# A change to a kernel

A Trainium2 kernel in Tile for eight cores. Each change is traced through the code before it is run; then its result is given, and at the end why.

## The inputs

From the reference program:

~~~python
D_MODEL = 1024
BATCH = 1
SEQ = 1024
DEPTH = 1
MIX_WIDTH = D_MODEL
GLA_WIDTH = MIX_WIDTH // 2
POOL_WIDTH = MIX_WIDTH - GLA_WIDTH
GLA_HEADS = 4
GLA_DV = GLA_WIDTH // GLA_HEADS
GLA_DK = GLA_DV // 2
GLA_KEY_WIDTH = GLA_HEADS * GLA_DK
GLA_GATE_RANK = 16
GLA_TAU = 16.0
GLA_CHUNK = 64
POOL_WINDOWS = (2, 4, 8, 16)
POOL_GROUPS = len(POOL_WINDOWS)
POOL_GROUP_WIDTH = POOL_WIDTH // POOL_GROUPS
PEER_HEADS = 8
PEER_NKEYS = 128
PEER_EXPERTS = PEER_NKEYS * PEER_NKEYS
PEER_QDIM = 256
PEER_HALF = PEER_QDIM // 2
PEER_TOPK = 16
PEER_TOKEN_BLOCK = 128
N_MOD = 6
EPS = 1e-6
IN_SIZES = (GLA_KEY_WIDTH, GLA_KEY_WIDTH, GLA_WIDTH, GLA_WIDTH, GLA_GATE_RANK, GLA_GATE_RANK, POOL_WIDTH)
IN_COLS = sum(IN_SIZES)
IN_SPLITS = tuple(int(s) for s in np.cumsum(IN_SIZES)[:-1])
kernel_name = "hybrid_gla_pool_peer_encoder_layer"
_drawn_inputs = setup_float32
def setup_float32(seed: int = 0) -> dict:
    key = jax.random.key(0)
    ks = jax.random.split(key, 24)
    L, D = DEPTH, D_MODEL
    f32 = jnp.float32
    def nrm(k, shape, scale):
        return jax.random.normal(k, shape, f32) * scale
    def gain(k, shape):
        return 1.0 + 0.01 * jax.random.normal(k, shape, f32)
    return {
        "x": jax.random.normal(ks[0], (BATCH, SEQ, D), f32),
        "c": jax.random.normal(ks[1], (BATCH, D), f32),
        "w_mod": nrm(ks[2], (L, D, N_MOD * D), 0.5 * D ** -0.5),
        "b_mod": nrm(ks[3], (L, N_MOD * D), 0.01),
        "g_pre_mix": gain(ks[4], (L, D)),
        "g_post_mix": gain(ks[5], (L, D)),
        "w_in": nrm(ks[6], (L, D, IN_COLS), D ** -0.5),
        "w_alpha_f": nrm(ks[7], (L, GLA_GATE_RANK, GLA_KEY_WIDTH), GLA_GATE_RANK ** -0.5),
        "b_alpha_f": nrm(ks[8], (L, GLA_KEY_WIDTH), 0.01),
        "w_alpha_b": nrm(ks[9], (L, GLA_GATE_RANK, GLA_KEY_WIDTH), GLA_GATE_RANK ** -0.5),
        "b_alpha_b": nrm(ks[10], (L, GLA_KEY_WIDTH), 0.01),
        "g_gla_head": gain(ks[11], (L, GLA_WIDTH)),
        "w_pool": nrm(ks[12], (L, POOL_GROUPS, POOL_GROUP_WIDTH, POOL_GROUP_WIDTH), POOL_GROUP_WIDTH ** -0.5),
        "pool_scale": gain(ks[13], (L, POOL_WIDTH)),
        "w_out": nrm(ks[14], (L, MIX_WIDTH, D), MIX_WIDTH ** -0.5),
        "g_pre_ffn": gain(ks[15], (L, D)),
        "g_post_ffn": gain(ks[16], (L, D)),
        "w_peer_q": nrm(ks[17], (L, D, PEER_HEADS * PEER_QDIM), D ** -0.5),
        "peer_sub_keys": nrm(ks[18], (L, PEER_HEADS, 2, PEER_NKEYS, PEER_HALF), PEER_HALF ** -0.5),
        "peer_u": nrm(ks[19], (L, PEER_EXPERTS, D), D ** -0.5),
        "peer_v": nrm(ks[20], (L, PEER_EXPERTS, D), PEER_HEADS ** -0.5),
    }
def setup_float32(seed=0):
    import zlib
    import numpy as np
    out = dict(_drawn_inputs(seed))
    spreads = {}
    factors = {'g_pre_mix': 2.835,
     'g_post_mix': 3.119,
     'b_alpha_f': 7.443,
     'b_alpha_b': 6.528,
     'g_gla_head': 4.303,
     'pool_scale': 3.539,
     'g_post_ffn': 8.0}
    for name, (base, spread) in spreads.items():
        noise = np.random.default_rng([zlib.crc32(name.encode()), seed]).standard_normal(out[name].shape)
        drawn = base * np.exp(spread * noise) if base else spread * noise
        out[name] = jnp.asarray(drawn.astype(out[name].dtype))
    for name, factor in factors.items():
        out[name] = (out[name] * factor).astype(out[name].dtype)
    return out
def setup_inputs():
    return {k: jnp.asarray(v).astype(jnp.bfloat16) for k, v in setup_float32(0).items()}
~~~

## The kernel

This version passes the check below. Parts that the changes do not touch are left out, as marked.

~~~python
import numpy as np
import concourse.bass as bass
from concourse import mybir
from concourse.kernels.custom_comms.mesh import (
    tile_mesh_allgather_device,
    tile_mesh_alltoall_device,
    tile_mesh_reducescatter_device,
)
A = mybir.AluOpType
AF = mybir.ActivationFunctionType
X = mybir.AxisListType.X
BF = mybir.dt.bfloat16
F32 = mybir.dt.float32
I32 = mybir.dt.int32
RG = [list(range(8))]
EPS = 1e-6
# ... lines 17 to 25 left out
def _bands():
    S = 1024
    out = np.zeros((4, 128, 5, 128), np.float32)
    for g, w in enumerate((2, 4, 8, 16)):
        full = np.zeros((S, S), np.float64)
        for t in range(S):
            lo, hi = max(t - w // 2, 0), min(t + w // 2, S)
            full[lo:hi, t] += 1.0 / (hi - lo)
            full[t, t] -= 1.0
        blk = lambda a, b: full[a * 128:(a + 1) * 128, b * 128:(b + 1) * 128]
        out[g, :, 0] = blk(0, 0)
        out[g, :, 1] = blk(3, 3)
        out[g, :, 2] = blk(7, 7)
        out[g, :, 3] = blk(2, 3)
        out[g, :, 4] = blk(4, 3)
    return out
def _gla_consts():
    j = np.arange(128)[:, None]
    i = np.arange(128)[None, :]
    same = (j // 64) == (i // 64)
    mf = 0.125 * (same & (j <= i)).astype(np.float32)
    mb = 0.125 * (same & (j > i)).astype(np.float32)
    cm = np.ones((128, 1024), np.float32)
    cm[:, ::64] = 0.0
    return np.concatenate([mf, mb, cm], axis=1)
def kernel(tc, ins, outs):
    nc = tc.nc
    V, S_, T, P, SY = nc.vector, nc.scalar, nc.tensor, nc.gpsimd, nc.sync
    out = outs[0]
    ENG = {mybir.EngineType.PE, mybir.EngineType.DVE, mybir.EngineType.Activation}
    def dbg(name, ap):
        if DEBUG:
            d = nc.dram_tensor("dbg_" + name, list(ap.shape), ap.dtype)
            nc.gpsimd.dma_start(out=d[:], in_=ap)
    pid = nc.partition_id()
# ... lines 61 to 66 stand in the diff
        ident = bp.tile([128, 128], F32, name="ident")
        identb = bp.tile([128, 128], BF, name="identb")
        onesf = bp.tile([128, 128], F32, name="onesf")
        UT = bp.tile([128, 8, 16, 128], BF, name="UT")
        vcol = bp.tile([128, 88], F32, name="vcol")
        mv = bp.tile([128, 48], F32, name="mv")
        xo = bp.tile([128, 1024], BF, name="xo")
        gs2 = bp.tile([128, 8], F32, name="gs2")
        gc = bp.tile([128, 16], F32, name="gc")
        h2hi = bp.tile([128, 8, 128], BF, name="h2hi")
# ... lines 77 to 79 left out
        x1 = bp.tile([128, 1024], F32, name="x1")
        G2 = bp.tile([128, 1024], F32, name="G2")
# ... lines 82 to 84 left out
        nh = bp.tile([128, 8], F32, name="nh")
        V.memset(nh[:], -0.5)
        V.memset(onesf[:], 1.0)
        P.affine_select(out=ident[:], in_=onesf[:], pattern=[[-1, 128]], compare_op=A.is_equal,
                        fill=0.0, base=0, channel_multiplier=1)
        V.tensor_copy(identb[:], ident[:])
        P.iota(iot[:], pattern=[[1, 128]], base=0, channel_multiplier=0)
        ps1_cm = tc.psum_pool(name="ps1", bufs=1)
        ps1 = ps1_cm.__enter__()
# ... lines 94 to 114 left out
        def vload(dst, names):
            r0 = 0
            for nm in names:
                n = ins[nm].shape[1] // 128
                SY.dma_start(out=dst[r0:r0 + n, :], in_=ins[nm][0, :].rearrange("(k p) -> k p", p=128))
                r0 += n
        xv = ins["x"][0].rearrange("(q e p) d -> p q e d", e=2, p=128)
        SY.dma_start(out=cT[:], in_=ins["c"][0, :].unsqueeze(1))
        SY.dma_start(out=wm1[:], in_=ins["w_mod"][0][:, 0:2048])
        SY.dma_start(out=xn[0][:], in_=xv[:, 0])
        SY.dma_start(out=Wc[:, :, 320:352], in_=win[:, :, 1536:1568])
        SY.dma_start(out=xn[1][:], in_=xv[:, 1])
        vload(vra, ("g_pre_mix", "b_mod"))
        SY.dma_start(out=wAb[0:16, 0:64], in_=ins["w_alpha_f"][0][:, bass.ds(hd * 64, 64)])
        SY.dma_start(out=wAb[16:32, 64:128], in_=ins["w_alpha_b"][0][:, bass.ds(hd * 64, 64)])
# ... lines 130 to 133 left out
        S_.activation(cth[:], c32[:], AF.Tanh)
        V.scalar_tensor_tensor(c32[:], cth[:], 1.0, c32[:], A.add, A.mult)
        V.tensor_copy(chl[:, 0:1], c32[:])
        V.tensor_tensor(chl[:, 1:2], c32[:], chl[:, 0:1], A.subtract)
# ... lines 138 to 140 left out
        def mod_part(wmt, o, n, dst):
            mps = ps1.tile([128, 512], F32, name="mps", tag="zn", bufs=2)
            for j in range(n):
                T.matmul(mps[:, 2 * j:2 * j + 2], wmt[:, j * 128:(j + 1) * 128], chl[:], start=True, stop=True)
            V.tensor_reduce(modp[:, o:o + n], mps[:, 0:2 * n].rearrange("p (j t) -> p j t", t=2), X, A.add)
            tile_mesh_allgather_device(tc, dst[:], modp[:, o:o + n], "R p f -> S p R f", replica_groups=RG)
        def mod_sum(src, o, n):
            V.tensor_reduce(mv[:, o:o + n], src[:].rearrange("p R f -> p f R"), X, A.add)
            V.tensor_tensor(mv[:, o:o + n], mv[:, o:o + n], vcol[:, 8 + o:8 + o + n], A.add)
# ... lines 150 to 152 left out
        junk = pz.tile([128, 1024], BF, name="junk", tag="jk")
        def x_tile(i, evac=True):
            tp = ps1.tile([128, 1024], BF, name="tp", tag="tp", bufs=2)
            xi = xn[i // 2][:, i % 2, :]
            for k in range(8):
                T.transpose(tp[:, k * 128:(k + 1) * 128], xi[:, k * 128:(k + 1) * 128], identb[:])
            if evac:
                V.tensor_copy(xT[:, :, i * 128:(i + 1) * 128], tp[:].rearrange("p (k t) -> p k t", k=8))
            S_.activation(junk[:], xi, AF.Square, accum_out=ssx[:, i:i + 1])
# ... lines 162 to 164 left out
        wat = ps1.tile([128, 1024], BF, name="wat", tag="tp", bufs=2)
        for k in range(8):
            T.transpose(wat[0:32, k * 128:(k + 1) * 128], Wc[:, k, 320:352], identb[:])
# ... lines 168 to 170 left out
        vps = ps1.tile([128, 1024], BF, name="vps", tag="tp", bufs=2)
        T.transpose(vps[:, 0:56], vra[:], identb[0:56, 0:56])
        V.tensor_copy(vcol[:, 0:56], vps[:, 0:56])
        wup = ps1.tile([128, 8, 128], F32, name="wup", tag="B", bufs=1)
# ... lines 175 to 180 left out
        SY.dma_start(out=xn[2][:], in_=xv[:, 2])
        SY.dma_start(out=xn[3][:], in_=xv[:, 3])
        SY.dma_start(out=Wc[:, :, 0:64], in_=win[:, :, bass.ds(hd * 64, 64)])
        SY.dma_start(out=Wc[:, :, 64:128], in_=win[:, :, bass.ds(hd * 64 + 256, 64)])
        SY.dma_start(out=Wc[:, :, 128:192], in_=win[:, :, bass.ds(pid * 64 + 512, 64)])
        SY.dma_start(out=Wc[:, :, 192:256], in_=win[:, :, bass.ds(pid * 64 + 1024, 64)])
        SY.dma_start(out=Wc[:, :, 256:320], in_=win[:, :, bass.ds(pid * 64 + 1568, 64)])
        SY.dma_start(out=bab[0:64, :], in_=ins["b_alpha_f"][0, bass.ds(hd * 64, 64)].unsqueeze(1))
        SY.dma_start(out=bab[64:128, :], in_=ins["b_alpha_b"][0, bass.ds(hd * 64, 64)].unsqueeze(1))
        SY.dma_start(out=wm2[:], in_=ins["w_mod"][0][:, 2048:6144])
        vload(vrb, ("g_post_mix", "g_pre_ffn", "g_post_ffn", "g_gla_head", "pool_scale"))
        SY.dma_start(out=glac[:], in_=glac_d[:, :])
        SY.dma_start(out=band[:], in_=bands_d[bass.ds(hd, 1), :, :, :].rearrange("o p a b -> (o p) a b"))
        SY.dma_start(out=xo[:], in_=ins["x"][0, bass.ds(pid * 128, 128), :])
# ... lines 195 to 260 left out
        SY.dma_start(out=wpool[:], in_=ins["w_pool"][0].rearrange("g c d -> c g d"))
        SY.dma_start(out=sk[:], in_=ins["peer_sub_keys"][0].rearrange("h s n d -> n (h s) d"))
        for q in range(2):
            SY.dma_start(out=wout[:, 4 * q:4 * q + 4, :],
# ... lines 265 to 267 left out
        def u_units(n, eng=None):
            for _ in range(n):
                if not units:
                    return
                j = units.pop(0)
                tp = ps1.tile([128, 1024], BF, name="tp", tag="tp", bufs=2)
                src = us[j // 2][:, j % 2, :] if j < 16 else sk[:, (j - 16) * 8:(j - 16) * 8 + 8, :].rearrange("p a b -> p (a b)")
                for k in range(8):
                    T.transpose(tp[:, k * 128:(k + 1) * 128], src[:, k * 128:(k + 1) * 128], identb[:])
                dst = UT[:, :, j, :] if j < 16 else skT[:, (j - 16) * 8:(j - 16) * 8 + 8, :]
                turn[0] += 1
                if eng == "A" or (eng is None and turn[0] % 2):
                    S_.activation(dst, tp[:].rearrange("p (k t) -> p k t", k=8), AF.Copy)
                else:
                    V.tensor_copy(dst, tp[:].rearrange("p (k t) -> p k t", k=8))
        zu = ps1.tile([128, 512], F32, name="zu", tag="zn", bufs=2)
        T.matmul(zu[:, 0:1], wA[:], za[:], start=True, stop=True)
        V.scalar_tensor_tensor(nba[:], zu[:, 0:1], -1.0, bab[:], A.mult, A.subtract)
        rbc = pz.tile([128, 1024], F32, name="rbc")
        for hf in range(2):
            rb = ps1.tile([128, 512], F32, name="rb", tag="zn", bufs=2)
            for i in range(4):
                T.matmul(rb[:, i * 128:(i + 1) * 128], rstdN[:, hf * 4 + i:hf * 4 + i + 1].to_broadcast([128, 128]), ident[:],
                         start=True, stop=True)
            S_.activation(rbc[:, hf * 512:(hf + 1) * 512], rb[:], AF.Copy)
        mod_part(wm2, 16, 32, mg2)
        vpb = ps1.tile([128, 1024], BF, name="vpb", tag="tp", bufs=2)
        T.transpose(vpb[:, 0:32], vrb[:], identb[0:32, 0:32])
        sp = pz.tile([128, 1024], F32, name="sp", tag="g1")
        for hf in range(2):
            sl = slice(hf * 512, (hf + 1) * 512)
            V.tensor_tensor(sp[:, sl], u[hf][:], rbc[:, sl], A.mult)
            S_.activation(sp[:, sl], sp[:, sl], AF.Softplus, scale=-1.0, bias=nba[:, 0:1])
        qk = ps1.tile([128, 1024], F32, name="qk", tag="B", bufs=1)
        for hf in range(2):
            for k in range(8):
                for hl in range(2):
                    T.matmul(qk[:, hf * 512:(hf + 1) * 512], W2[:, k, hl, 0:128], xT[:, k, hf * 512:(hf + 1) * 512],
                             start=k + hl == 0, stop=k + hl == 8)
# ... lines 307 to 309 left out
        V.tensor_tensor_scan(Bc[0:64, :], glac[0:64, 256:1280], sp[0:64, :], 0.0, A.mult, A.add)
        V.tensor_tensor_scan(Bc[64:128, ::-1], glac[64:128, 256:1280], sp[64:128, ::-1], 0.0, A.mult, A.add)
        S_.activation(eb[:, 0:1024], Bc[:], AF.Exp, scale=-1.0 / 16)
        S_.activation(enb[:], Bc[:], AF.Exp, scale=1.0 / 16)
        ZB = pz.tile([128, 192], F32, name="ZB")
        zbp = ps1.tile([128, 512], F32, name="zbp", tag="tp", bufs=2)
        for k in range(8):
            for hl in range(2):
                T.matmul(zbp[:, 0:192], shl[:, k, hl:hl + 1].to_broadcast([128, 128]), Wc[:, k, 128:320],
                         start=k + hl == 0, stop=k + hl == 8)
        S_.activation(ZB[:], zbp[:, 0:192], AF.Copy)
        zN = pz.tile([128, 8, 192], F32, name="zN")
        def z_tile(i):
            zn = ps1.tile([128, 512], F32, name="zn", tag="zn", bufs=2)
            for k in range(8):
                for hl in range(2):
                    T.matmul(zn[:, 0:192], xT[:, k, i * 128:(i + 1) * 128], W2[:, k, hl, 128:320],
                             start=k + hl == 0, stop=k + hl == 8)
            if i < 6:
                S_.activation(zN[:, i, :], zn[:, 0:192], AF.Copy, scale=rstdN[:, i:i + 1])
                P.tensor_tensor(zN[:, i, :], zN[:, i, :], ZB[:], A.add)
            else:
                V.scalar_tensor_tensor(zN[:, i, :], zn[:, 0:192], rstdN[:, i:i + 1], ZB[:], A.mult, A.add)
# ... lines 333 to 336 left out
        for dst, o in ((k2, 64), (q2, 0)):
            for hf in range(2):
                sl = slice(hf * 512, (hf + 1) * 512)
                V.tensor_tensor(dst[o:o + 64, sl], qk[o:o + 64, sl], rbc[o:o + 64, sl], A.mult)
        z_tile(0)
        S_.activation(k2[0:64, :], k2[64:128, :], AF.Copy)
        z_tile(1)
        S_.activation(q2[64:128, :], q2[0:64, :], AF.Copy)
# ... lines 345 to 351 left out
        V.scalar_tensor_tensor(k2[:], k2[:], zkd[:, 0:1], enb[:], A.add, A.mult)
        ke = pz.tile([128, 1024], F32, name="ke", tag="g1")
        V.tensor_tensor(ke[:].rearrange("p (n c) -> p n c", c=64), k2[:].rearrange("p (n c) -> p n c", c=64),
                        gam[:].unsqueeze(2).to_broadcast([128, 16, 64]), A.mult)
        V.scalar_tensor_tensor(q2[:], q2[:], zqd[:, 0:1], eb[:, 0:1024], A.add, A.mult)
# ... lines 357 to 360 left out
        V.scalar_tensor_tensor(gs2[:], mv[:, 32:40], 1.0, vcol[:, 64:72], A.add, A.mult)
        keN = pz.tile([128, 8, 128], F32, name="keN", tag="Bc")
        for hf in range(2):
            kp = ps1.tile([128, 512], F32, name="kp", tag="tp", bufs=2)
            for i in range(4):
                T.transpose(kp[:, i * 128:(i + 1) * 128], ke[:, (hf * 4 + i) * 128:(hf * 4 + i + 1) * 128], ident[:])
            S_.activation(keN[:, hf * 4:hf * 4 + 4, :].rearrange("p a b -> p (a b)"), kp[:], AF.Copy, scale=0.125)
        u_units(1, "A")
        z_tile(3)
        bandb = pz.tile([128, 2, 5, 128], BF, name="bandb", tag="Wu")
        pzb = pz.tile([128, 2, 8, 64], BF, name="pzb", tag="waT")
        P.tensor_copy(bandb[:, 0], band[:])
        P.tensor_tensor(bandb[:, 1], band[:], bandb[:, 0], A.subtract)
# ... lines 374 to 379 stand in the diff
            sf = ps1.tile([128, 4, 128], F32, name="sf", tag="tp", bufs=2)
            sb = ps1.tile([128, 4, 128], F32, name="sb", tag="tp", bufs=2)
            for i in range(4):
                sl = slice((hf * 4 + i) * 128, (hf * 4 + i + 1) * 128)
                T.matmul(sf[:, i, :], k2[0:64, sl], q2[0:64, sl], start=True, stop=True)
                T.matmul(sb[:, i, :], k2[64:128, sl], q2[64:128, sl], start=True, stop=True)
            hs = slice(hf * 4, hf * 4 + 4)
            V.tensor_tensor(sc[:, hs, :], sf[:], glac[:, None, 0:128].to_broadcast([128, 4, 128]), A.mult)
            V.tensor_tensor(t2[:, hs, :], sb[:], glac[:, None, 128:256].to_broadcast([128, 4, 128]), A.mult)
# ... lines 389 to 395 stand in the diff
        gt = ps1.tile([128, 512], F32, name="gt", tag="tp", bufs=2)
        T.transpose(gt[0:16, 0:128], gc[:], ident[:])
        gct = pz.tile([16, 128], F32, name="gct", tag="jk")
        S_.activation(gct[:], gt[0:16, 0:128], AF.Copy)
        SY.dma_start(out=gdr[:], in_=gct[:])
        SY.dma_start(out=G1[:], in_=gdr[0:8, :].flatten().unsqueeze(0).to_broadcast([128, 1024]))
        SY.dma_start(out=G2[:], in_=gdr[8:16, :].flatten().unsqueeze(0).to_broadcast([128, 1024]))
        u_units(1, "A")
        z_tile(5)
        u2_mm(4)
        u_units(1, "A")
        z_tile(6)
        scores(1)
        u2_mm(5)
        z_tile(7)
        Us = Ust[:]
        Uv = U2[:].rearrange("p e i v -> p v i e")
        Us4 = Us.rearrange("p (v i e) -> p v i e", i=8, e=2)
        V.tensor_copy(Us4[:, :, 0:6], Uv[:, :, 0:6])
        u2_mm(6)
        u2_mm(7)
        GB = pz.tile([128, 4, 1024], F32, name="GB", tag="xT")
        Sx = pz.tile([128, 1032], F32, name="Sx", tag="g2")
        th = GB[:, 2, 0:512].rearrange("p (a b) -> p a b", a=8)
        osq = GB[:, 2, 512:1024].rearrange("p (a b) -> p a b", a=8)
# ... lines 421 to 427 stand in the diff
        V.tensor_tensor_scan(Sx[64:128, 0:1024][:, ::-1], gzf[64:128, ::-1], Us[64:128, ::-1], 0.0, A.mult, A.add)
        O = ps1.tile([128, 8, 64], F32, name="O", tag="zn", bufs=2)
        for i in range(8):
            T.matmul(O[:, i, :], sc[:, i, :], zN[:, i, 0:64], start=i == 0, stop=False)
            T.matmul(O[:, i, :], t2[:, i, :], zN[:, i, 0:64], start=False, stop=False)
        payP = pz.tile([128, 8, 64], F32, name="payP", tag="jk")
        pp = ps1.tile([128, 8, 64], F32, name="pp", tag="zn", bufs=2)
# ... lines 435 to 447 left out
        S_.activation(payP[:], pp[:], AF.Copy)
        tile_mesh_alltoall_device(tc, rcvP[:], payP[:], replica_groups=RG)
        S_.activation(th, zN[:, :, 64:128], AF.Tanh, scale=0.5)
        V.scalar_tensor_tensor(th, th, 1.0, zN[:, :, 64:128], A.add, A.mult)
# ... lines 452 to 457 left out
        S_.activation(osq, O[:], AF.Square)
        V.scalar_tensor_tensor(payG[:, :, 0:64], O[:], 0.5, th, A.mult, A.mult)
        V.tensor_reduce(payG[:, :, 64], osq, X, A.add)
        tile_mesh_alltoall_device(tc, rcvG[:], payG[:], replica_groups=RG)
        pz_cm.__exit__(None, None, None)
        p2_cm = tc.sbuf_pool(name="p2", bufs=1, reuse_waits="tile")
        p2 = p2_cm.__enter__()
        wq = p2.tile([128, 8, 2048], BF, name="wq")
        us += [p2.tile([128, 2, 1024], BF, name=f"us{n}") for n in range(4, 8)]
        wqv = ins["w_peer_q"][0].rearrange("(k p) n -> p k n", p=128)
        SY.dma_start(out=wq[:, 0:1, :], in_=wqv[:, 0:1, :])
        for j2 in range(4, 8):
            u_load(j2)
        for k in range(1, 8):
            SY.dma_start(out=wq[:, k:k + 1, :], in_=wqv[:, k:k + 1, :])
        mh = p2.tile([128, 8, 128], BF, name="mh")
        ml = p2.tile([128, 8, 128], BF, name="ml")
        ph = p2.tile([128, 4, 128], BF, name="ph")
        pl = p2.tile([128, 4, 128], BF, name="pl")
        junk = p2.tile([128, 1024], BF, name="junk2")
        hp = p2.tile([128, 2, 512], F32, name="hp")
        def split(dst, src, scales):
            for f in range(4):
                if f < 2:
                    S_.activation(hp[:, dst, f * 128:(f + 1) * 128], src[0][:, f, :], AF.Copy,
# ... lines 483 to 488 left out
            V.tensor_tensor(ml[:, dst * 4:dst * 4 + 4, :].rearrange("p a b -> p (a b)"), hp[:, dst, :], d, A.subtract)
        tpl = ps1.tile([128, 4, 128], F32, name="tpl", tag="tp", bufs=2)
        for f in range(4):
            T.transpose(tpl[:, f, :], rcvP[:, 2 * f:2 * f + 2, :].rearrange("p a b -> p (a b)"), ident[:])
        S_.activation(ph[:], tpl[:], AF.Copy)
        V.tensor_tensor(pl[:], tpl[:], ph[:], A.subtract)
        yt = [ps1.tile([128, 2, 128], F32, name="yt", tag="zn", bufs=2) for _ in range(2)]
# ... lines 496 to 500 left out
        u_units(1, "A")
        mx = [ps1.tile([128, 512], F32, name=f"mx{hf}", tag=f"A{hf}", bufs=1) for hf in range(2)]
        def mix(fs, hf, start, stop):
            for hl in range(2):
                for f in fs:
                    T.matmul(mx[hf][:], (mh, ml)[hl][:, f, :], wout[:, f, hf * 512:(hf + 1) * 512],
                             start=start and f == fs[0] and hl == 0, stop=stop and f == fs[-1] and hl == 1)
        mix((4, 5, 6, 7), 0, True, False)
        rsh = p2.tile([128, 4], F32, name="rsh")
        rv = rcvG[:].rearrange("p (h e) f -> p h e f", e=2)
        onN = p2.tile([128, 4, 2, 64], F32, name="onN")
        V.tensor_tensor(rsh[:], rv[:, :, 0, 64], rv[:, :, 1, 64], A.add)
        V.tensor_scalar(rsh[:], rsh[:], 1.0 / 128, EPS, A.mult, A.add)
        P.tensor_tensor(rsh[:], rsh[:], nh[:, 0:4], A.pow)
        V.tensor_tensor(onN[:], rv[:, :, :, 0:64], rsh[:].unsqueeze(2).unsqueeze(3).to_broadcast([128, 4, 2, 64]), A.mult)
        ton = [ps1.tile([128, 2, 128], F32, name="ton", tag="zn", bufs=2) for _ in range(2)]
        for f in range(4):
            T.transpose(ton[f // 2][:, f % 2, :], onN[:, f, :, :].rearrange("p a b -> p (a b)"), ident[:])
# ... lines 519 to 521 left out
        sm = p2.tile([128, 8], F32, name="sm")
        def rstd(dst, a):
            V.tensor_tensor(dst, sm[:, a:a + 1], sm[:, a + 1:a + 2], A.add)
            V.tensor_scalar(dst, dst, 1.0 / 1024, EPS, A.mult, A.add)
            P.tensor_tensor(dst, dst, nh[:, 0:1], A.pow)
        mg = p2.tile([128, 1024], F32, name="mg")
        for hf in range(2):
            sl = slice(hf * 512, (hf + 1) * 512)
            mix((0, 1, 2, 3), hf, False, True)
            S_.activation(junk[:, sl], mx[hf][:], AF.Square, accum_out=sm[:, hf:hf + 1])
            if hf:
                rstd(sm[:, 2:3], 0)
            V.tensor_tensor(mg[:, sl], mx[hf][:], G1[:, sl], A.mult)
        u_units(2, "A")
        for hf in range(2):
            sl = slice(hf * 512, (hf + 1) * 512)
            V.scalar_tensor_tensor(x1[:, sl], mg[:, sl], sm[:, 2:3], xo[:, sl], A.mult, A.add)
            S_.activation(junk[:, sl], x1[:, sl], AF.Square, accum_out=sm[:, 4 + hf:5 + hf])
        u_units(1, "V")
        rstd(sm[:, 6:7], 4)
        u_units(3, "A")
        h2n = p2.tile([128, 1024], F32, name="h2n")
        h2lo = p2.tile([128, 8, 128], BF, name="h2lo")
        h2f = p2.tile([128, 8, 128], F32, name="h2f")
        th2s = []
        for hf in range(2):
            V.tensor_scalar(h2n[:, hf * 512:(hf + 1) * 512], x1[:, hf * 512:(hf + 1) * 512], sm[:, 6:7], None, A.mult)
            th2 = ps1.tile([128, 4, 128], F32, name="th2", tag="zn", bufs=2)
            for i in range(4):
                T.transpose(th2[:, i, :], h2n[:, (hf * 4 + i) * 128:(hf * 4 + i + 1) * 128], ident[:])
            th2s.append(th2)
            for i in range(4):
                k = hf * 4 + i
                if hf == 0:
                    S_.activation(h2hi[:, k, :], th2[:, i, :], AF.Identity, scale=gs2[:, k:k + 1], bias=mv[:, 24 + k:25 + k])
                else:
                    V.tensor_scalar(h2hi[:, k, :], th2[:, i, :], gs2[:, k:k + 1], mv[:, 24 + k:25 + k], A.mult, A.add)
        tile_mesh_allgather_device(tc, h2a[:].rearrange("p k (R t) -> p k R t", R=8), h2hi[:],
                                   "R p k t -> S p k R t", replica_groups=RG)
        for hf in range(2):
            for i in range(4):
                k = hf * 4 + i
                if hf == 0:
                    S_.activation(h2f[:, k, :], th2s[hf][:, i, :], AF.Identity, scale=gs2[:, k:k + 1], bias=mv[:, 24 + k:25 + k])
                else:
                    V.tensor_scalar(h2f[:, k, :], th2s[hf][:, i, :], gs2[:, k:k + 1], mv[:, 24 + k:25 + k], A.mult, A.add)
        del th2s, th2
        V.tensor_tensor(h2lo[:], h2f[:], h2hi[:], A.subtract)
        dbg("x1", x1[:]); dbg("h2hi", h2hi[:]); dbg("h2lo", h2lo[:])
        u_units(2, "A")
# ... lines 572 to 594 stand in the diff
            for m in range(4):
                T.matmul(spn[:, m, :], qh[:, m, :], skT[:, g * 4 + m, :], start=True, stop=False)
                T.matmul(spn[:, m, :], ql[:, m, :], skT[:, g * 4 + m, :], start=False, stop=True)
            V.scalar_tensor_tensor(sP[:, g * 4:g * 4 + 4, :], spn[:].bitcast(I32), -128,
                                   iot[:, None, :].to_broadcast([128, 4, 128]), A.bitwise_and, A.bitwise_or)
            for r in range(g * 4, g * 4 + 4):
                tmp = p2.tile([128, 128], F32, name="tmp", bufs=2)
# ... lines 602 to 611 stand in the diff
        ps1_cm.__exit__(None, None, None)
        man.__exit__(None, None, None)
        with tc.sbuf_pool(name="p3", bufs=1, reuse_waits="tile") as p3, tc.psum_pool(name="ps3", bufs=1, reuse_waits="tile") as ps3, \
                tc.sbuf_pool(name="pv", bufs=1, side="right", reuse_waits="tile") as pv, \
                tc.manual_schedule(engines=ENG):
            Vt = pv.tile([128, 16, 1024], BF, name="Vt")
            vvv = ins["peer_v"][0].rearrange("(j p) d -> p j d", p=128)
            for q in range(8):
                SY.dma_start(out=Vt[:, 2 * q:2 * q + 2, :], in_=vvv[:, 2 * q:2 * q + 2, :])
# ... lines 621 to 625 left out
            def a_blocks(n):
                for _ in range(n):
                    if not ablk:
                        return
                    hf, j = ablk.pop(0)
                    pa_ = ps3.tile([128, 4, 128], F32, name="pa_", tag="pa", bufs=4)
                    for k in range(8):
                        T.matmul(pa_[:].rearrange("p a b -> p (a b)"), UT[:, k, j, :], h2a[:, k, hf * 512:(hf + 1) * 512],
                                 start=k == 0, stop=k == 7)
                    S_.activation(Ag[:, hf * 4:hf * 4 + 4, j, :], pa_[:], AF.Gelu)
            a_blocks(8)
            with tc.sbuf_pool(name="pt", bufs=1, reuse_waits="tile") as pt:
# ... lines 638 to 644 left out
                code = pt.tile([128, 8, 50], F32, name="code")
                for dst, src in ((cand, vv), (code, ixf)):
                    o = 0
                    for a, n in ((0, 16), (1, 8), (2, 5), (3, 4), (4, 3), (5, 2), (6, 2), (7, 2)):
                        V.tensor_tensor(dst[:, :, o:o + n], src[:, :, 1, 0:n],
                                        src[:, :, 0, a:a + 1].to_broadcast([128, 8, n]), A.add)
                        o += n
                    V.tensor_tensor(dst[:, :, 42:50], src[:, :, 0, 8:16], src[:, :, 1, 0:1].to_broadcast([128, 8, 8]), A.add)
# ... lines 653 to 659 left out
                pos = pt.tile([128, 50], F32, name="pos")
                posk = pt.tile([128, 50], F32, name="posk")
                P.iota(pos[:], pattern=[[-1, 50]], base=63, channel_multiplier=0, allow_small_or_imprecise_dtypes=True)
                V.tensor_scalar(posk[:], pos[:], 16384.0, None, A.mult)
                V.tensor_tensor(code[:], code[:], posk[:, None, :].to_broadcast([128, 8, 50]), A.add)
                ex = pt.tile([128, 8, 50], F32, name="ex")
                c1 = pt.tile([128, 8, 1], F32, name="c1")
# ... lines 667 to 673 stand in the diff
                V.tensor_tensor(code[:], code[:], msk[:], A.mult)
                V.scalar_tensor_tensor(ex[:], ex[:], 0.5, pos[:, None, :].to_broadcast([128, 8, 50]), A.mult, A.add)
                V.tensor_tensor(ex[:], ex[:], msk[:], A.mult)
                kx = pt.tile([128, 8, 16], F32, name="kx")
                kg = pt.tile([128, 8, 16], F32, name="kg")
                top16(kx, code[:])
                top16(kg, ex[:])
# ... lines 681 to 691 left out
                V.tensor_tensor(kg[:], kg[:], pf[:], A.subtract)
                zs = pt.tile([128, 8], F32, name="zs")
                V.tensor_reduce(zs[:], kg[:], X, A.add)
                V.reciprocal(zs[:], zs[:])
                V.tensor_tensor(i12[:, 2, :].rearrange("p (a b) -> p a b", b=16), kg[:],
                                zs[:].unsqueeze(2).to_broadcast([128, 8, 16]), A.mult)
                ep = ps3.tile([128, 1024], BF, name="ep", tag="pg", bufs=2)
                for n in range(3):
                    T.transpose(ep[:, n * 128:(n + 1) * 128], i12[:, n, :], identb[:])
                V.tensor_copy(i1T[:], ep[:, 0:128])
# ... lines 702 to 707 stand in the diff
                def c_mul(pn, hf, jh):
                    sel = (slice(None), slice(hf * 4, hf * 4 + 4), slice(jh * 8, jh * 8 + 8))
                    a = Ag[sel + (slice(pn * 32, pn * 32 + 32),)]
                    V.tensor_tensor(a, a, Gr[pn][sel], A.mult)
                with tc.sbuf_pool(name="pg", bufs=1, reuse_waits="tile") as pg:
                    io3 = pg.tile([128, 128, CH], BF, name="io3")
                    P.iota(io3[:], pattern=[[1, 128], [0, CH]], base=0, channel_multiplier=0,
                           allow_small_or_imprecise_dtypes=True)
                    for pn in range(NP):
# ... lines 717 to 719 left out
                        Gs = pg.tile([128, 8, 16, 32], BF, name="Gs", bufs=2)
                        for q in range(32 // CH):
                            t0 = pn * 32 + q * CH
                            bsh = [128, 128, CH]
                            E1 = pg.tile(bsh, BF, name="E1", bufs=2)
                            E2 = pg.tile(bsh, BF, name="E2", bufs=2)
                            V.tensor_tensor(E1[:], io3[:], i1T[:, None, t0:t0 + CH].to_broadcast(bsh), A.is_equal)
                            V.tensor_tensor(E2[:], io3[:], i2T[:, None, t0:t0 + CH].to_broadcast(bsh), A.is_equal)
# ... lines 728 to 734 stand in the diff
                                tt = q * CH + b * 4
                                S_.activation(Gs[:].rearrange("p s j t -> p (s j) t")[:, :, tt:tt + 4],
                                              gq[:].rearrange("p t e -> p e t"), AF.Copy)
                        tile_mesh_alltoall_device(tc, Gr[pn][:].rearrange("p s j t -> p s (j t)"),
                                                  Gs[:].rearrange("p s j t -> p s (j t)"), replica_groups=RG)
                    a_blocks(32)
                for jh in range(2):
                    for pn in range(2):
                        c_mul(pn, 1, jh)
                for pn in (2, 3):
                    for hf in range(2):
                        for jh in range(2):
                            c_mul(pn, hf, jh)
                with tc.sbuf_pool(name="py", bufs=1, reuse_waits="tile") as py:
                    ob = py.tile([128, 1024], BF, name="ob")
# ... lines 750 to 818 stand in the diff
~~~

## The check

Each version is built for the chip and then run in the instruction-level simulator with its race detector on. The run must end, and the outputs must be finite and agree with the reference within bounds. A version can fail by a data race, a semaphore race, a deadlock, NaN or inf, wrong values, a read of memory that it has not written, or a refusal by the build. The simulator fills memory that was never written with NaN and refuses most reads of bytes that still belong to an earlier tile. Tile gives a tile its slot at its first write; tiles of one tag take their slots in the order in which the code first writes them, while other ready work may be reordered; a deadlock over slots is found when the kernel is built. The race detector takes semaphore waits and drains, with what follows from them, as order. Queue order serves between TensorE's matmuls and transposes, except in the row-tile case below; on another engine it does not order a compute instruction's write after an earlier compute instruction's read, whatever the distance. It also counts as data races, when nothing orders them, two engines on one PSUM bank and 32-partition quadrant, reads included; two matmuls from different row tiles of one tiling mode into one bank and quadrant; and two Pool instructions in which different Q7 cores both read or both write the same 16 partitions, the cores being counted from each operand's start partition. A wait on an engine's compute instruction covers its earlier compute instructions. Most reads of SBUF or PSUM bytes last written under another tensor's name are refused, padding included.

## Change 1, to the kernel above

~~~diff
--- before.py
+++ after.py
@@ -61,6 +61,7 @@
     hd = pid // 2
     bands_d = nc.inline_tensor(_bands(), name="bands")
     glac_d = nc.inline_tensor(_gla_consts(), name="glac")
+    idr = nc.inline_tensor(np.tile(np.eye(32, dtype=np.float32), (4, 1)), name="idr")
     with tc.sbuf_pool(name="base", bufs=1) as bp, \
             tc.tile_pool(name="dram", bufs=1, space=bass.MemoryType.DRAM) as dp:
         gdr = dp.tile([16, 128], F32, name="gdr")
@@ -374,6 +375,7 @@
         z_tile(4)
         Ust = pz.tile([128, 1024], F32, name="Ust", tag="g3")
         U2 = ps1.tile([128, 2, 8, 64], F32, name="U2", tag="B", bufs=1)
+        U2b = [ps1.tile([128, 2, 64], F32, name=f"U2b{e}", tag=f"A{e}", bufs=1) for e in range(2)]
         GS = pz.tile([128, 2, 8, 128], F32, name="GS", tag="wm2")
         sc, t2 = GS[:, 0], GS[:, 1]
         def scores(hf):
@@ -389,7 +391,7 @@
         def u2_mm(i):
             for e in range(2):
                 o = e * 64
-                T.matmul(U2[:, e, i, :], keN[o:o + 64, i, :], zN[o:o + 64, i, 0:64], start=True, stop=True)
+                T.matmul(U2[:, e, i, :] if i < 6 else U2b[e][:, i - 6, :], keN[o:o + 64, i, :], zN[o:o + 64, i, 0:64], start=True, stop=True)
         scores(0)
         for i in range(4):
             u2_mm(i)
@@ -421,7 +423,8 @@
         gz3 = GB[:, 3, :].rearrange("p (v n) -> p v n", n=16)
         S_.activation(gz3, gz[:, None, :].to_broadcast([128, 64, 16]), AF.Copy)
         gzf = GB[:, 3, :]
-        V.tensor_copy(Us4[:, :, 6:8], Uv[:, :, 6:8])
+        for e in range(2):
+            V.tensor_copy(Us4[:, :, 6:8, e], U2b[e][:].rearrange("p i v -> p v i"))
         S_.activation(pzb[:, 0], zN[:, :, 128:192], AF.Copy)
         P.tensor_tensor(pzb[:, 1], zN[:, :, 128:192], pzb[:, 0], A.subtract)
         V.tensor_tensor_scan(Sx[0:64, 2:1026], gzf[0:64, :], Us[0:64, :], 0.0, A.mult, A.add)
@@ -572,23 +575,6 @@
         sP = p2.tile([128, 16, 128], I32, name="sP")
         sF = sP[:].bitcast(F32)
         qhl = {}
-        def q_mm(g):
-            qp = ps1.tile([128, 4, 128], F32, name="qp", tag="zn", bufs=2)
-            for m in range(4):
-                if g:
-                    u_units(1)
-                for hl, k in [(0, k) for k in range(8)] + ([(1, k) for k in range(8)] if g else []):
-                    T.matmul(qp[:, m, :], wq[:, k, (g * 4 + m) * 128:(g * 4 + m + 1) * 128],
-                             (h2hi, h2lo)[hl][:, k, :], start=k + hl == 0 and (g > 0 or m == 0), stop=k + hl == 8)
-            if not g:
-                for m in range(4):
-                    for k in range(8):
-                        T.matmul(qp[:, m, :], wq[:, k, m * 128:(m + 1) * 128], h2lo[:, k, :], start=False, stop=m + k == 10)
-            qh = p2.tile([128, 4, 128], BF, name="qh", bufs=2)
-            ql = p2.tile([128, 4, 128], BF, name="ql", bufs=2)
-            S_.activation(qh[:], qp[:], AF.Copy)
-            V.tensor_tensor(ql[:], qp[:], qh[:], A.subtract)
-            qhl[g] = (qh, ql)
         def s_mm(g):
             qh, ql = qhl[g]
             spn = ps1.tile([128, 4, 128], F32, name="spn", tag="tp", bufs=2)
@@ -602,10 +588,26 @@
                 V.max(v16[:, r, 0:8], sF[:, r, :])
                 V.match_replace(tmp[:], v16[:, r, 0:8], sF[:, r, :], -3.0e38)
                 V.max(v16[:, r, 8:16], tmp[:])
-        q_mm(0)
-        for g in range(1, 4):
-            q_mm(g)
-            s_mm(g - 1)
+        for g in range(4):
+            qp = ps1.tile([128, 4, 128], F32, name="qp", tag="zn", bufs=2)
+            for m in range(4):
+                for hl, k in [(0, k) for k in range(8)] + ([(1, k) for k in range(8)] if g else []):
+                    T.matmul(qp[:, m, :], wq[:, k, (g * 4 + m) * 128:(g * 4 + m + 1) * 128],
+                             (h2hi, h2lo)[hl][:, k, :], start=k + hl == 0 and (g > 0 or m == 0), stop=k + hl == 8)
+                if g and m == 1:
+                    s_mm(g - 1)
+                elif g and m % 2 == 0:
+                    u_units(1, "A")
+            if not g:
+                for m in range(4):
+                    for k in range(8):
+                        T.matmul(qp[:, m, :], wq[:, k, m * 128:(m + 1) * 128], h2lo[:, k, :], start=False, stop=m + k == 10)
+            qh = p2.tile([128, 4, 128], BF, name="qh", bufs=2)
+            ql = p2.tile([128, 4, 128], BF, name="ql", bufs=2)
+            S_.activation(qh[:], qp[:], AF.Copy)
+            V.tensor_tensor(ql[:], qp[:], qh[:], A.subtract)
+            qhl[g] = (qh, ql)
+        u_units(32, "A")
         s_mm(3)
         p2_cm.__exit__(None, None, None)
         pw_cm.__exit__(None, None, None)
@@ -667,7 +669,7 @@
                 V.tensor_reduce(c1[:], cand[:], X, A.max)
                 V.tensor_tensor(ex[:], cand[:], c1[:].to_broadcast([128, 8, 50]), A.subtract)
                 S_.activation(ex[:], ex[:], AF.Exp)
-                a_blocks(8)
+                a_blocks(9)
                 top16(c8, cand[:])
                 msk = pt.tile([128, 8, 50], F32, name="msk")
                 V.tensor_tensor(msk[:], cand[:], c8[:, :, 15:16].to_broadcast([128, 8, 50]), A.is_ge)
@@ -702,6 +704,7 @@
                 V.tensor_copy(i2T[:], ep[:, 128:256])
                 V.tensor_copy(gT[:], ep[:, 256:384])
             a_blocks(2)
+            half = 0
             NP, CH = 4, 16
             with tc.sbuf_pool(name="pe", bufs=1, reuse_waits="tile") as pe:
                 Gr = [pe.tile([128, 8, 16, 32], BF, name=f"Gr{n}") for n in range(NP)]
@@ -728,7 +731,9 @@
                             V.tensor_tensor(E2[:], E2[:], gT[:, None, t0:t0 + CH].to_broadcast(bsh), A.mult)
                             for b in range(CH // 4):
                                 if b % 2 == 0:
-                                    a_blocks(1)
+                                    if half % 4 != 3 or half == 15:
+                                        a_blocks(1)
+                                    half += 1
                                 gq = ps3.tile([128, 4, 128], F32, name="gq", tag="pg", bufs=2)
                                 for t in range(4):
                                     T.matmul(gq[:, t, :], E2[:, :, b * 4 + t], E1[:, :, b * 4 + t], start=True, stop=True)
@@ -750,69 +755,115 @@
                     sm2 = py.tile([128, 4], F32, name="sm2")
                     jk = py.tile([128, 1024], BF, name="jk")
                     ov = out[0].rearrange("(r p) d -> p r d", p=128)
+                    YT = [py.tile([128, 2048], BF, name=f"YT{n}") for n in range(2)]
+                    r4s = [py.tile([128, 4, 256], F32, name=f"r4{n}") for n in range(2)]
+                    rbs = [py.tile([128, 256], BF, name=f"rb{n}") for n in range(2)]
+                    yg = py.tile([128, 1024], F32, name="yg")
+                    x1t = py.tile([128, 256], F32, name="x1t")
+                    G2t = py.tile([128, 256], F32, name="G2t")
+                    ygt = py.tile([128, 256], F32, name="ygt")
+                    obt = py.tile([128, 256], BF, name="obt")
+                    blk = py.tile([128, 4, 32], F32, name="blk")
+                    for a in range(4):
+                        SY.dma_start(out=x1t[a * 32:a * 32 + 32, :], in_=x1[96:128, a * 256:(a + 1) * 256])
+                        SY.dma_start(out=G2t[a * 32:a * 32 + 32, :],
+                                     in_=gdr[8 + 2 * a:10 + 2 * a, :].flatten().unsqueeze(0).to_broadcast([32, 256]))
+                        SY.dma_start(out=blk[:, a, :], in_=idr[:, :])
                     CHK = ((0, 64), (64, 32), (96, 32))
-                    YT = [py.tile([128, 8, 4, 64], BF, name=f"YT{n}") for n in range(2)]
-                    rY = [py.tile([128, 8, 4, 64], BF, name=f"rY{n}") for n in range(4)]
-                    r4 = py.tile([128, 4, 256], F32, name="r4")
-                    yg = py.tile([128, 1024], F32, name="yg")
-                    def b_piece(c, dq):
+                    G0 = Gr[0][:].rearrange("p s j t -> p (s j t)")
+                    G1_ = Gr[1][:].rearrange("p s j t -> p (s j t)")
+                    PIECE = {(0, 0): (0, 4, G0[:, 0:2048]), (0, 1): (4, 4, G0[:, 2048:4096]),
+                             (1, 0): (0, 4, G1_[:, 0:1024]), (1, 1): (4, 4, G1_[:, 1024:2048]),
+                             (2, 0): (0, 4, G1_[:, 2048:3072]), (2, 1): (4, 2, G1_[:, 3072:3584]),
+                             (2, 2): (6, 2, G1_[:, 3584:4096])}
+                    turnY = [0]
+                    def b_piece(c, q):
                         t0, n = CHK[c]
-                        Y, r = YT[dq][:, :, :, 0:n], rY[c % 2 * 2 + dq][:, :, :, 0:n]
-                        if n < 64:
-                            Y = YT[dq][:].rearrange("p s a t -> p (s a t)")[:, 0:32 * n].rearrange("p (s a t) -> p s a t", s=8, t=n)
-                            r = rY[c % 2 * 2 + dq][:].rearrange("p s a t -> p (s a t)")[:, 0:32 * n].rearrange("p (s a t) -> p s a t", s=8, t=n)
-                        for d4 in range(4):
-                            dt = dq * 4 + d4
+                        d0, nd, r = PIECE[c, q]
+                        Y = YT[turnY[0] % 2][:, 0:8 * nd * n].rearrange("p (s a t) -> p s a t", s=8, t=n)
+                        turnY[0] += 1
+                        for a in range(nd):
+                            dt = d0 + a
                             yp = ps3.tile([128, 512], F32, name="yp", tag="pa", bufs=4)
                             for j in range(16):
                                 T.matmul(yp[:, 0:8 * n], Vt[:, j, dt * 128:(dt + 1) * 128],
                                          Ag[:, :, j, t0:t0 + n], start=j == 0, stop=j == 15)
                             ypv = yp[:, 0:8 * n].rearrange("p (s t) -> p s t", t=n)
-                            if d4 % 2:
-                                S_.activation(Y[:, :, d4, :], ypv, AF.Copy)
+                            if (c, q) == (2, 2) and a == 0:
+                                V.tensor_copy(Y[:, :, a, :], ypv)
                             else:
-                                V.tensor_copy(Y[:, :, d4, :], ypv)
-                        tile_mesh_alltoall_device(tc, r.rearrange("p s a t -> p s (a t)"),
+                                S_.activation(Y[:, :, a, :], ypv, AF.Copy)
+                        tile_mesh_alltoall_device(tc, r.rearrange("p (s f) -> p s f", s=8),
                                                   Y.rearrange("p s a t -> p s (a t)"), replica_groups=RG)
-                        return r
-                    def gather(c, dq, r, y2):
-                        t0, n = CHK[c]
-                        f = r.rearrange("p s a t -> p s (a t)")
-                        w = 4 * n
+                    def tree(c, q):
+                        d0, nd, r = PIECE[c, q]
+                        w = nd * CHK[c][1]
+                        r4, rb = r4s[q % 2], rbs[q % 2]
+                        f = r.rearrange("p (s f) -> p s f", s=8)
                         V.tensor_tensor(r4[:, :, 0:w], f[:, 0:4], f[:, 4:8], A.add)
                         V.tensor_tensor(r4[:, 0:2, 0:w], r4[:, 0:2, 0:w], r4[:, 2:4, 0:w], A.add)
-                        V.tensor_tensor(r4[:, 0, 0:w], r4[:, 0, 0:w], r4[:, 1, 0:w], A.add)
-                        for d4 in range(4):
-                            T.matmul(y2[dq][t0:t0 + n, d4 * 128:(d4 + 1) * 128], r4[:, 0, d4 * n:(d4 + 1) * n], ident[:],
-                                     start=True, stop=True)
-                    def finish(c, y2):
+                        V.tensor_tensor(rb[:, 0:w], r4[:, 0, 0:w], r4[:, 1, 0:w], A.add)
+                    def fold(c, q):
+                        t0, n = CHK[c]
+                        d0, nd, r = PIECE[c, q]
+                        rb = rbs[q % 2]
+                        for a in range(nd):
+                            d = d0 + a
+                            o = y2[q][t0:t0 + n, a * 128:(a + 1) * 128] if c < 2 else \
+                                y3[d // 2 * 32:d // 2 * 32 + 32, d % 2 * 128:d % 2 * 128 + 128]
+                            if (c, q) == (2, 2):
+                                for sr in range(8):
+                                    T.matmul(o, r.rearrange("p (s a t) -> p s a t", s=8, t=n)[:, sr, a, :], identb[:],
+                                             start=sr == 0, stop=sr == 7)
+                            else:
+                                T.matmul(o, rb[:, a * n:(a + 1) * n], identb[:], start=True, stop=True)
+                    def finish(c):
                         t0, n = CHK[c]
                         ts = slice(t0, t0 + n)
                         for dq in range(2):
                             sl = slice(dq * 512, (dq + 1) * 512)
                             S_.activation(jk[ts, sl], y2[dq][ts], AF.Square, accum_out=sm2[ts, dq:dq + 1])
-                        V.tensor_tensor(yg[ts, 0:512], y2[0][ts], G2[ts, 0:512], A.mult)
+                            V.tensor_tensor(yg[ts, sl], y2[dq][ts], G2[ts, sl], A.mult)
                         V.tensor_tensor(sm2[ts, 2:3], sm2[ts, 0:1], sm2[ts, 1:2], A.add)
                         V.tensor_scalar(sm2[ts, 2:3], sm2[ts, 2:3], 1.0 / 1024, EPS, A.mult, A.add)
                         P.tensor_tensor(sm2[ts, 2:3], sm2[ts, 2:3], nh[ts, 0:1], A.pow)
-                        V.tensor_tensor(yg[ts, 512:1024], y2[1][ts], G2[ts, 512:1024], A.mult)
                         oa = bp.tile([128, 8, 1024], BF, name="oa", tag="h2a")
                         V.scalar_tensor_tensor(ob[ts], yg[ts], sm2[ts, 2:3], x1[ts], A.mult, A.add)
                         tile_mesh_allgather_device(tc, oa[ts], ob[ts], "R p f -> S p R f", replica_groups=RG)
                         SY.dma_start(out=ov[ts], in_=oa[ts])
                     y2 = [ps3.tile([128, 512], F32, name=f"y2{dq}", tag=f"y2{dq}", bufs=1) for dq in range(2)]
-                    r00 = b_piece(0, 0)
-                    r01 = b_piece(0, 1)
-                    r10 = b_piece(1, 0)
-                    gather(0, 0, r00, y2)
-                    gather(0, 1, r01, y2)
-                    finish(0, y2)
-                    r11 = b_piece(1, 1)
-                    r20 = b_piece(2, 0)
-                    gather(1, 0, r10, y2)
-                    gather(1, 1, r11, y2)
-                    finish(1, y2)
-                    r21 = b_piece(2, 1)
-                    gather(2, 0, r20, y2)
-                    gather(2, 1, r21, y2)
-                    finish(2, y2)
+                    b_piece(0, 0)
+                    b_piece(0, 1)
+                    b_piece(1, 0)
+                    tree(0, 0)
+                    tree(0, 1)
+                    b_piece(1, 1)
+                    fold(0, 0)
+                    fold(0, 1)
+                    finish(0)
+                    b_piece(2, 0)
+                    tree(1, 0)
+                    tree(1, 1)
+                    fold(1, 0)
+                    fold(1, 1)
+                    finish(1)
+                    y3 = ps3.tile([128, 256], F32, name="y3", tag="pg", bufs=2)
+                    sq = ps3.tile([128, 1], F32, name="sq", tag="y20", bufs=1)
+                    b_piece(2, 1)
+                    tree(2, 0)
+                    b_piece(2, 2)
+                    fold(2, 0)
+                    tree(2, 1)
+                    fold(2, 1)
+                    fold(2, 2)
+                    S_.activation(jk[:, 0:256], y3[:], AF.Square, accum_out=sm2[:, 3:4])
+                    V.tensor_tensor(ygt[:], y3[:], G2t[:], A.mult)
+                    T.matmul(sq[:], blk[:].rearrange("p a b -> p (a b)"), sm2[:, 3:4], start=True, stop=True)
+                    V.tensor_scalar(sm2[:, 2:3], sq[:], 1.0 / 1024, EPS, A.mult, A.add)
+                    P.tensor_tensor(sm2[:, 2:3], sm2[:, 2:3], nh[:, 0:1], A.pow)
+                    V.scalar_tensor_tensor(obt[:], ygt[:], sm2[:, 2:3], x1t[:], A.mult, A.add)
+                    ot = py.tile([128, 8, 256], BF, name="ot")
+                    tile_mesh_allgather_device(tc, ot[:], obt[:], "R p f -> S p R f", replica_groups=RG)
+                    ovt = out[0].rearrange("(r q t) (a d) -> q a t r d", r=8, q=4, a=4)
+                    for a in range(4):
+                        SY.dma_start(out=ovt[3, a], in_=ot[a * 32:a * 32 + 32])
~~~

### Trace

1. The hunks in order.
 - `idr`: an inline DRAM table, [128,32] fp32.
 - `U2b`: two PSUM tiles, tags A0 and A1.
 - `u2_mm`: i = 6, 7 go to `U2b[e]`.
 - The `Us4[:, :, 6:8]` copy is split by e.
 - `q_mm` is inlined into a loop; `s_mm(g-1)` moves inside group g; `u_units` calls move (tags zn, tp).
 - `a_blocks(8)` becomes 9, and a `half` counter skips some calls.
 - The tail: pieces received into `Gr[0]`, `Gr[1]`; `tree`, `fold`; `y3` (tag pg), `sq` (tag y20); new SBUF tiles in `py`; last chunk in a 4x32 layout.

2. U2b banks. `U2` is [128,2,8,64] fp32, 4 KiB, so e selects a bank. `U2b[0]` and `U2b[1]` take 512 bytes each in tags A0 and A1, one bank each. `u2_mm` uses K = 64 rows at o = 0 or 64, two row tiles. Do two row tiles meet in one bank? Row tile 0 writes only `U2b[0]`, row tile 64 only `U2b[1]`. Each `start=True` matmul for i = 7 clears bits in the bank, not the data of i = 6, which is finished, so nothing is lost.

3. Who else holds A0 and A1? `mx` takes them later, first written in `mix((4,5,6,7), 0, ...)`, after the V copies that read `U2b`. Their earlier holder lies in left-out lines; it is probably `u[hf]`, whose printed read is in the `sp` loop, before `scores(0)`. Tags B and zn show the same pattern of successive tiles under bound names (`wup`, `qk`, `U2`), so a bound Python name does not hold a slot.

4. Values. `Us4` is (p v i e). `Us4[:, :, 6:8, e]` is [128,64,2], and `U2b[e]` as "p i v -> p v i" is [128,64,2]. The first copy reads i 0:6, written by `u2_mm(0..5)`. All 1024 columns of `Us` are covered before the scan. Removing i = 6, 7 from `U2` also removes a wait of PE on the first copy; no bytes are shared, so it is not needed.

5. The q loop. g = 0: only m = 0, k = 0 has start; m = 1..3 find clear bits and overwrite; the `h2lo` pass then adds, and stop falls at m+k = 10, that is m = 3, k = 7. g = 1: each m starts, runs 16 matmuls and finishes before the next m starts, so a later start clears no open sum. `s_mm(0)` after m = 1 writes `spn`, another bank. `qhl[0]` was set at the end of g = 0. Middle and last: g = 3 calls `s_mm(2)`, and `s_mm(3)` follows the loop.

6. Slots in that loop. `qp(g)` needs `qp(g-2)` free; its readers qh and ql were issued in g-2. `qh(g)` reuses the slot of `qh(g-2)`, read by `s_mm(g-2)` inside g-1. For tag tp: the unit at m = 0 is emptied by ACT, `spn` by V, the unit at m = 2 by ACT. ACT's order is qh(g-1), unit, unit, qh(g); V's is ql(g-1), the `s_mm` work, ql(g). PE's order agrees with both, so no cycle forms.

7. Is `skT` ready for `s_mm(0)`? The units with j of 16 and 17 fill it. Formerly four units came out in `q_mm(1)` before `s_mm(0)`; now one does, at m = 0. Printed earlier pops total 3 + 1 + 2 + 1 + 3 + 2 = 12, and left-out lines may pop more. The initial order of `units` is left out. `us[4..7]` exist only in p2 while `sk` loads in the early phase, so an order with 16 and 17 before 8..15 is natural, and then pop 10 completes `skT`. This stays the one open dependency; the printed lines show no failure. `u_units(32, "A")` empties the list before p2 ends, so UT is complete.

8. a_blocks. The list holds hf, j, presumably 32 entries. Printed calls: 8 + 9 + 2 = 19 before the loop. The loop has 4 x 2 x 4 = 32 trips of b, 16 of them even; `half` = 3, 7, 11 skip and 15 does not, giving 13. 19 + 13 = 32, and the `a_blocks(32)` after the loop catches a remainder. Blocks of hf 0 are complete after 16, earlier than any in-loop use; the printed `c_mul(pn, 1, jh)` comes after all.

9. Receiving into Gr. `Gr[n]` holds 8*16*32 = 4096 bf16. Piece (0,0) needs 8*4*64 = 2048; (0,1) takes 2048:4096; (1,0), (1,1), (2,0) take 1024 each; (2,1) and (2,2) 512 each, ending at 4096. No piece overlaps another. Can a peer write before this core's `c_mul` has read `Gr`? All `c_mul` on pn 0 and 1 precede `b_piece` in the program and touch the same tile, so the collective's destination has a WAR dependency; the collective's ready signals, on which peers wait, carry it across cores. The former `rY[c % 2 * 2 + dq]` was also received into twice and rested on it. Reads name the same `Gr` tensors.

10. YT alternates: 00, 10, 20, 22 in YT0, 01, 11, 21 in YT1; tracked against the earlier send. Widths: 8*4*64 = 2048 fits. `tree` w: 256, 128, 128, and 64 for (2,1). `rbs[q]` is refilled by `tree(1, q)` after `fold(0, q)`; `tree(2,0)` after `fold(1,0)`.

11. fold. Stationary `rb[:, a*n:(a+1)*n]` is [128, n], moving `identb` [128,128]: output [n,128] = transpose of the piece, both bf16. c = 0: y2 partitions 0:64; c = 1: 64:96. c = 2: d = 0..7 maps to partitions d//2*32 and columns d%2*128; d = 7 gives 96:128, 128:256. Legal column starts. (2,2) accumulates 8 source blocks; d = 6 closes before d = 7's start clears its bits in quadrant 96. The bf16 rounding of `rb` costs about 2^-9 of a value that ends as bf16, so it is small.

12. PSUM collisions. ACT squares `y3`, V multiplies `y3`: the same bank, serialized within a tensor by Tile. `sq` in tag y20 is first written after `finish(1)` read `y2[0]`; no later fold with c < 2 occurs. Banks: pa 4, pg 2, y20, y21 make 8.

13. The transposed tail. `x1t` row a*32+t is x1 row 96+t, columns a*256. `G2t` takes gdr rows 8+2a and 9+2a, 256 values, matching `G2`'s slice. `blk[p,a,m]` is 1 where p%32 == m, so `sq` at (a,m) sums the four column blocks of token m. fp32 for both operands, N = 1, like `zu`. `ot` [128,8,256] is stored by `ovt[3, a]`, shape [32,8,256], rows r*128+96+t. Rows 0..95 come from `finish`.

14. Pool cores. `finish(1)`'s pow starts at partition 64, so core 0 takes 64:80; the last pow starts at 0, so core 4 takes 64:80, reading `nh` and writing `sm2` as well. Is it ordered? V's `ob` instruction for chunk 1 waits on the first pow; the later V `tensor_scalar` on `sm2[:, 2:3]` follows that wait, and the last pow waits on it. The chain consists of semaphore waits, so it is ordered.

15. Space in `py`: dropped `rY` 16 KiB and `r4` 4 KiB; added r4s 8, rbs 1, x1t, G2t, ygt 3, obt 0.5, blk 0.5, ot 4, in all 17 KiB. It shrinks by 3 KiB.

16. Deadlock in the tail? V's `tree(2,0)` waits on peers' (2,0) sends, issued before their (2,1). V's evacuation in `b_piece(2,2)` stands behind it; peers need nothing of (2,2) to send (2,0). All cores issue collectives in one order, so this closes.

17. Weighing. No printed line fails. The riskiest new access is the remote write into `Gr[0]`, closed by the tile dependency on `c_mul` and the ready signals. The remaining doubt is the order of `units` for `skT`, which would give an unwritten read. The forecast is a pass.

Verdict before the run: it passes the check (chance of passing: 86 in 100).

### Result

The version passed the check.

## Why change 1 passed

A near version failed with a data race:

~~~text
concourse.bass_interp.WorkerRaceCondition: Worker process crashed during simulation: 3 (exit code 1), 5 (exit code 1), 8 (exit code 1)
[cut]
~~~

From that version to this one:

~~~diff
--- before.py
+++ after.py
@@ -375,6 +375,6 @@
         z_tile(4)
         Ust = pz.tile([128, 1024], F32, name="Ust", tag="g3")
-        U2 = ps1.tile([128, 2, 6, 64], F32, name="U2", tag="B", bufs=1)
-        U2b = ps1.tile([128, 2, 2, 64], F32, name="U2b", tag="A1", bufs=1)
+        U2 = ps1.tile([128, 2, 8, 64], F32, name="U2", tag="B", bufs=1)
+        U2b = [ps1.tile([128, 2, 64], F32, name=f"U2b{e}", tag=f"A{e}", bufs=1) for e in range(2)]
         GS = pz.tile([128, 2, 8, 128], F32, name="GS", tag="wm2")
         sc, t2 = GS[:, 0], GS[:, 1]
@@ -392,5 +392,5 @@
             for e in range(2):
                 o = e * 64
-                T.matmul(U2[:, e, i, :] if i < 6 else U2b[:, e, i - 6, :], keN[o:o + 64, i, :], zN[o:o + 64, i, 0:64], start=True, stop=True)
+                T.matmul(U2[:, e, i, :] if i < 6 else U2b[e][:, i - 6, :], keN[o:o + 64, i, :], zN[o:o + 64, i, 0:64], start=True, stop=True)
         scores(0)
         for i in range(4):
@@ -414,5 +414,5 @@
         Uv = U2[:].rearrange("p e i v -> p v i e")
         Us4 = Us.rearrange("p (v i e) -> p v i e", i=8, e=2)
-        V.tensor_copy(Us4[:, :, 0:6], Uv)
+        V.tensor_copy(Us4[:, :, 0:6], Uv[:, :, 0:6])
         u2_mm(6)
         u2_mm(7)
@@ -424,5 +424,6 @@
         S_.activation(gz3, gz[:, None, :].to_broadcast([128, 64, 16]), AF.Copy)
         gzf = GB[:, 3, :]
-        V.tensor_copy(Us4[:, :, 6:8], U2b[:].rearrange("p e i v -> p v i e"))
+        for e in range(2):
+            V.tensor_copy(Us4[:, :, 6:8, e], U2b[e][:].rearrange("p i v -> p v i"))
         S_.activation(pzb[:, 0], zN[:, :, 128:192], AF.Copy)
         P.tensor_tensor(pzb[:, 1], zN[:, :, 128:192], pzb[:, 0], A.subtract)
~~~

The place that could most easily break is `u2_mm`. For each `i` it issues two matmuls with K = 64, from `keN[o:o + 64, i, :]` at `o` = 0 and 64, so they come from two row tiles, and each writes all 128 output partitions. The deciding rule, from the check and the PSUM page of the Trainium skill: different row tiles of one tiling mode must not write one bank and quadrant at the same time, and TensorE queue order does not serve across such row tiles. Nothing in the pair makes one wait for the other.

Here `U2` is `[128, 2, 8, 64]` fp32, so `e` steps 2048 bytes, exactly one bank, and `U2b[e]` has its own tag `A{e}`. The two row tiles never share a bank.

The near version broke this twice. `[128, 2, 6, 64]` makes `e` step 1536 bytes, so for `i` = 0 and 1 the `e` = 1 outputs lie at bytes 1536 to 2048, in the bank of `e` = 0. The single `U2b` of `[128, 2, 2, 64]` is 1024 bytes, so both `e` of `i` = 6 and 7 share one bank. The message reports a race but names no pair; likely it is the `i` = 0 pair, issued first. On trn2 such a pair is measured to raise error 1004 from 4 fp32 columns; these have 64. This kernel was not run there.

The trace in hindsight. The forecast was right. Step 2 decided it: it saw two row tiles, `e` selecting a bank in `U2`, and "Row tile 0 writes only `U2b[0]`, row tile 64 only `U2b[1]`", which is the line the near version lacked. The reason in step 4 is too weak: the first copy and the writes for `i` = 6, 7 shared no bytes in the earlier kernel either, yet they shared banks, and two engines on one bank and quadrant count as a race. The wait is not needed now because `U2b[e]` lies in other banks than `U2`. Recounted: 12 printed pops, 19 + 13 = 32 blocks, 20 KiB dropped against 17 KiB added. Step 3 guessed `u[hf]` as the earlier holder of A0 and A1; step 7 supposed the order of `units`; step 8 presumed 32 entries in `ablk`. The pass settles that `skT` was written before `s_mm(0)` read it and that the tags caused no deadlock. Step 17 ranked the write into `Gr[0]` as riskiest; the near run shows the bank split of `u2_mm` to be a real risk too.

To carry over. When a PSUM tile written by matmuls from different row tiles is resized or split, work out the byte stride of the row-tile index and check that each row tile keeps a bank of its own.
